# A change to a kernel

A Trainium2 kernel in Tile for eight cores. Each change is traced through the code before it is run; then its result is given, and at the end why.

## The inputs

From the reference program:

~~~python
D_MODEL = 1024
BATCH = 1
SEQ = 1024
DEPTH = 1
HEAD_DIM = 64
NSA_HEADS = 4
NSA_KV_HEADS = 1
NSA_GROUP = NSA_HEADS // NSA_KV_HEADS
CMP_BLOCK = 32
CMP_STRIDE = 16
SEL_BLOCK = 32
SEL_TOPK = 4
WINDOW = 512
FORCE_SCORE = 1.0e4
S5_WIDTH = 256
S5_GROUP = 16
S5_GROUPS = S5_WIDTH // S5_GROUP
S5_STATE = 64
SB_HEADS = 4
D_FF = 2048
CONV_WIDTH = 3
Q_BLOCK = 128
NORM_EPS = 1e-6
NEG_INF = -1e30
N_BRANCHES = 3
NSA_Q = NSA_HEADS * HEAD_DIM
NSA_KV = NSA_KV_HEADS * HEAD_DIM
SB_WIDTH = SB_HEADS * HEAD_DIM
OFF_NSA_Q = 0
OFF_CMP = OFF_NSA_Q + NSA_Q
OFF_SEL = OFF_CMP + 2 * NSA_KV
OFF_WIN = OFF_SEL + 2 * NSA_KV
OFF_NSA_G = OFF_WIN + 2 * NSA_KV
OFF_S5 = OFF_NSA_G + NSA_HEADS * 3
OFF_SB = OFF_S5 + S5_WIDTH
OFF_MG = OFF_SB + 3 * SB_WIDTH
IN_COLS = OFF_MG + N_BRANCHES * D_MODEL
kernel_name = 'hybrid_nsa_s5_stickbreak_convffn'
~~~

The reference program's inputs, by name, type and shape, before any split over the cores:

~~~text
x: bfloat16 [1, 1024, 1024]
norm_mix: bfloat16 [1, 1024]
w_in: bfloat16 [1, 1024, 4748]
nsa_q_gain: bfloat16 [1, 64]
nsa_k_gain: bfloat16 [1, 3, 64]
cmp_pe: bfloat16 [1, 32, 64]
cmp_wk: bfloat16 [1, 1, 32, 64, 64]
cmp_wv: bfloat16 [1, 1, 32, 64, 64]
s5_a_re: bfloat16 [1, 16, 64]
s5_a_im: bfloat16 [1, 16, 64]
s5_log_dt: bfloat16 [1, 16]
s5_b_re: bfloat16 [1, 16, 64, 16]
s5_b_im: bfloat16 [1, 16, 64, 16]
s5_c_re: bfloat16 [1, 16, 16, 64]
s5_c_im: bfloat16 [1, 16, 16, 64]
s5_d: bfloat16 [1, 16, 16]
s5_w_glu: bfloat16 [1, 256, 256]
w_br_nsa: bfloat16 [1, 256, 1024]
w_br_s5: bfloat16 [1, 256, 1024]
w_br_sb: bfloat16 [1, 256, 1024]
w_out: bfloat16 [1, 1024, 1024]
norm_ffn: bfloat16 [1, 1024]
w_up: bfloat16 [1, 1024, 4096]
conv_w: bfloat16 [1, 3, 4096]
conv_b: bfloat16 [1, 4096]
w_down: bfloat16 [1, 2048, 1024]
~~~

## The kernel

This version passes the check below. Parts that the changes do not touch are left out, as marked.

~~~python
import math
import numpy as np
import ml_dtypes
import concourse.bass as bass
import concourse.tile as tile
from concourse.libnrt import (PhysicalAddress, crosses_d2d, dma_engine_bitmask_d2d, dma_engine_full_bitmask,
                              logical_to_physical_core_id)
from concourse import mybir
from concourse.kernels.custom_comms.mesh import tile_mesh_alltoall_device
F32 = mybir.dt.float32
BF = mybir.dt.bfloat16
AF = mybir.ActivationFunctionType
OP = mybir.AluOpType
AX = mybir.AxisListType
NEG = -1e30
GROUPS = [list(range(8))]
MAGIC = 12582912.0
EPS = 1e-6
SLOPES = [2.0 ** (-2.0 * (i + 1)) for i in range(4)]
PAY = 102
def input_shard_spec():
    g = (None, ("core_a", "core_b", "hbm"), None)
    g4 = (None, ("core_a", "core_b", "hbm"), None, None)
    return {
        "s5_a_re": g, "s5_a_im": g, "s5_log_dt": (None, ("core_a", "core_b", "hbm")),
        "s5_b_re": g4, "s5_b_im": g4, "s5_c_re": g4, "s5_c_im": g4, "s5_d": g,
    }
# ... lines 28 to 95 left out
def kernel(tc, ins, outs):
    nc = tc.nc
    V, S, G, T = nc.vector, nc.scalar, nc.gpsimd, nc.tensor
# ... lines 99 to 109 left out
    with ExitStack() as es:
        cp = es.enter_context(tc.tile_pool(name="const", bufs=1))
        wst = es.enter_context(tc.tile_pool(name="wst", bufs=5))
        pp = es.enter_context(tc.tile_pool(name="psum", bufs=7, space=bass.MemoryType.PSUM))
        pacc = es.enter_context(tc.tile_pool(name="pacc", bufs=1, space=bass.MemoryType.PSUM))
        def chunk(shape, name):
            return wst.tile(shape, BF, name=name, tag="w")
        def ps(shape, dt=F32, name="ps"):
            return pp.tile(shape, dt, name=name, tag="ps")
        cur = {}
        KEEP = {"cb", "ptf", "gT", "cwT", "hTw", "epst", "onef", "xo", "xh", "Gt", "send", "recv", "oaT"}
        def c1(shape, dt=F32, name=None, tag=None):
            return (cp if name in KEEP else cur["c"]).tile(shape, dt, name=name, **({"tag": tag} if tag else {}))
        def w1(shape, dt=F32, name=None, bufs=None):
            return cur["w"].tile(shape, dt, name=name, tag=name, **({"bufs": bufs} if bufs else {}))
        done = set()
        def need(*names):
            while not all(n in done for n in names):
                yield
        def weave(*gens):
            gens = [g if isinstance(g, tuple) else (g, 1) for g in gens]
            while gens:
                for e in list(gens):
                    for _ in range(e[1]):
                        if next(e[0], gens) is gens:
                            gens.remove(e)
                            break
        pending, loaded = [], []
        def after(later, earlier, sync=False):
            tc.add_manual_dep(later.ins, earlier.ins.name, mybir.DependencyInfo(
                mybir.DependencyClass.Sync if sync else mybir.DependencyClass.NoSync, mybir.DependencyReason.DATA), reason="order")
        def act(out, in_, func, **kw):
            i = S.activation(out, in_, func, **kw)
            after(i, loaded[-1])
            pending.append(i)
        def table(set_name):
            ld = S.preload_act_table_set(set_name)
            for i in pending + loaded[-1:]:
                after(ld, i)
            pending.clear()
            loaded.append(ld)
        mix = ExitStack()
        cur["c"] = mix.enter_context(tc.tile_pool(name="mix", bufs=1))
        cur["w"] = mix.enter_context(tc.tile_pool(name="mixw", bufs=2))
        x = ins["x"]
        wr = ins["w_in"][0].rearrange("(k p) c -> p k c", p=128)
        cb = c1([128, cbc.shape[1]], BF, "cb")
        cf = c1([128, cfc.shape[1]], F32, "cf")
# ... lines 158 to 163 left out
        s5cn = c1([32, 2, 64], BF, "s5cn")
        g3 = c1([128, 4, 64], BF, "g3")
        ptf = c1([128, ptab.shape[2]], F32, "ptf")
        ptb = c1([128, 256], BF, "ptb")
# ... lines 168 to 170 left out
        A = c1([128, 512], BF, "sbA")
        G.memset(A[:], 0.0)
        pf = pacc.tile([128, 512], F32, name="pf", tag="acc")
        def keep_warm(n, tile):
            for _ in range(n):
                T.matmul(tile[:], A[:, 0:128], A[:], start=True, stop=True)
        keep_warm(8, pf)
        table("natural_log_exp_and_others")
        nc.sync.dma_start(out=cb[:, 0:128], in_=d_cb[:, 0:128])
        nc.sync.dma_start(out=xo[:], in_=x[0, bass.ds(128 * pid, 128), :])
        nc.sync.dma_start(out=xh[:], in_=x[0, bass.ds(xrow, 2), :])
        S.dma_start(out=nrm[0:8, :], in_=ins["norm_mix"][0].rearrange("(k p) -> k p", p=128))
        S.dma_start(out=nrm[8:16, :], in_=ins["norm_ffn"][0].rearrange("(k p) -> k p", p=128))
        nc.sync.dma_start(out=wA[:, :, 0:320], in_=wr[:, :, 0:320])
        nc.sync.dma_start(out=wA[:, :, 320:652], in_=wr[:, :, 320:652])
        nc.sync.dma_start(out=cf[:], in_=d_cf[:, :])
        nc.sync.dma_start(out=wB[:, :, 0:512], in_=wr[:, :, 652:1164])
        nc.sync.dma_start(out=wB[:, :, 512:1024], in_=wr[:, :, 1164:1676])
        S.dma_start(out=g3[:, 0, :], in_=ins["nsa_q_gain"][0:1, :].to_broadcast([128, 64]))
        S.dma_start(out=g3[:, 1:4, :].rearrange("p j d -> p (j d)"),
                    in_=ins["nsa_k_gain"][0].rearrange("j d -> (j d)").unsqueeze(0).to_broadcast([128, 192]))
        S.dma_start(out=s5p[:, 0:1], in_=ins["s5_a_re"][0].rearrange("g p -> (g p)").unsqueeze(1))
        S.dma_start(out=s5p[:, 1:2], in_=ins["s5_a_im"][0].rearrange("g p -> (g p)").unsqueeze(1))
        for g in range(2):
            S.dma_start(out=s5p[64 * g:64 * g + 64, 2:3], in_=ins["s5_log_dt"][0:1, g:g + 1].to_broadcast([64, 1]))
        ident = cb[:, 0:128]
        ident4 = ident.unsqueeze(1).to_broadcast([128, 4, 128])
# ... lines 198 to 201 left out
        identf = cf[:, 0:128]
        G.dma_start(out=s5b[:, 0, :], in_=ins["s5_b_re"][0].rearrange("g p c -> (g p) c"))
        G.dma_start(out=s5b[:, 1, :], in_=ins["s5_b_im"][0].rearrange("g p c -> (g p) c"))
        G.dma_start(out=s5cn[:, 0, :], in_=ins["s5_c_re"][0].rearrange("g c p -> (g c) p"))
        G.dma_start(out=s5cn[:, 1, :], in_=ins["s5_c_im"][0].rearrange("g c p -> (g c) p"))
        for t_ in range(4):
            G.dma_start(out=s5d[32 * t_:32 * t_ + 32, :], in_=ins["s5_d"][0].rearrange("g c -> (g c)").unsqueeze(1))
        cbias = ptf[:, 0:256].rearrange("p (h n) -> p h n", h=4)
        cok, selV, selC, selX, hmask = ptf[:, 256:320], ptf[:, 320:352], ptf[:, 352:384], ptf[:, 384:416], ptf[:, 416:546]
# ... lines 211 to 215 left out
        Qwin = c1([128, 512], BF, "Qwin")
        wk2 = c1([128, 32, 64], BF, "wk2")
        wv2 = c1([128, 16, 64], BF, "wv2")
        pe3 = c1([16, 128], BF, "pe3")
# ... lines 220 to 227 left out
        def part(*shape):
            n = math.prod(shape)
            off[0] += n
            v = front[:, off[0] - n:off[0]]
            names = "abcd"[:len(shape)]
            return v.rearrange("p (" + " ".join(names) + ") -> p " + " ".join(names), **dict(zip(names, shape)))
        sab, mine, nat, qk, hg, hlo = part(8, 256), part(4, 128), part(3, 128), part(2, 256), part(8, 130), part(8, 128)
        un = front[:, off[0]:off[0] + 256]
        G.memset(sab[:], 0.0)
        VV = c1([128, 12, 2, 65], BF, "VV")
        VVl = c1([128, 5, 2, 65], BF, "VVl")
        def rsq(out, in_, scale, p=128):
            act(out, in_, AF.Ln, bias=epst[0:p, :], scale=scale)
            act(out, out, AF.Exp, scale=-0.5)
        gT = c1([128, 16], F32, "gT")
        cwT = c1([128, 128], F32, "cwT")
        peT = c1([64, 32], BF, "peT")
        gq = c1([128, 3, 64], F32, "gq")
        peT3 = c1([128, 16], BF, "peT3")
        hTw = c1([128, 8, 130], BF, "hTw")
        U = c1([128, 256], BF, "U")
        shared = {}
        gb = gT[:, 0:8].unsqueeze(2)
        p_ = ps([128, 16], BF)
# ... lines 252 to 254 left out
        rs = c1([128, 2], F32, "rs")
        jk = w1([128, 1024], BF, "sbe")
        S.activation(jk[:], xo[:], AF.Square, accum_out=ss[:, 0:1])
        xt = [ps([128, 4, 128], BF) for _ in range(2)]
# ... lines 259 to 263 left out
        for j in range(2):
            k4 = slice(4 * j, 4 * j + 4)
            xf = w1([128, 4, 128], F32, "kct")
            V.tensor_tensor(xf[:], xt[j][:], gT[:, k4].unsqueeze(2).to_broadcast([128, 4, 128]), OP.mult)
            S.copy(hg[:, k4, 2:130], xf[:])
            V.tensor_tensor(hlo[:, k4], xf[:], hg[:, k4, 2:130], OP.subtract)
        V.tensor_tensor(hg[:, :, 0:2], xt2[:], gb.to_broadcast([128, 8, 2]), OP.mult)
        jk = w1([128, 1024], BF, "sbe")
        S.activation(jk[0:2, :], xh[:], AF.Square, accum_out=ss[0:2, 1:2])
        rsq(rs[:, 0:1], ss[:, 0:1], 1.0 / 1024)
        rsq(rs[0:2, 1:2], ss[0:2, 1:2], 1.0 / 1024, p=2)
        r1 = rs[:, 0:1]
        def tok(lhs_w, w0, w1_, lo=False):
            p_ = ps([128, w1_ - w0])
            for k in range(8):
                T.matmul(p_[:], hg[:, k, 2:130], lhs_w[:, k, w0:w1_], start=k == 0, stop=k == 7 and not lo)
            if lo:
                for k in range(8):
                    T.matmul(p_[:], hlo[:, k], lhs_w[:, k, w0:w1_], start=False, stop=k == 7)
            return p_
        qf = c1([128, 268], F32, "qf")
        keep_warm(4, pf)
        p1 = tok(wA, 0, 320, True)
        kcf = c1([128, 64], F32, "kcf")
        V.tensor_scalar(kcf[:], p1[:, 256:320], r1, None, OP.mult)
        V.tensor_copy(nat[:, 0, 0:64], kcf[:])
        V.tensor_tensor(nat[:, 0, 64:128], kcf[:], nat[:, 0, 0:64], OP.subtract)
        p2 = tok(wA, 320, 652)
        kv = p2[:, 64:320].rearrange("p (a b d) -> p a b d", a=2, b=2)
        kf = c1([128, 2, 64], F32, "kf")
        V.tensor_scalar(kf[:], kv[:, :, 0], r1, None, OP.mult)
        k2s = c1([128, 2], F32, "k2s")
        for i in range(2):
            jk2 = w1([128, 64], F32, "jk2", bufs=1)
            V.scalar_tensor_tensor(jk2[:], kf[:, i], 1.0, kf[:, i], OP.mult, OP.mult, accum_out=k2s[:, i:i + 1])
        rsq(k2s[:], k2s[:], 1.0 / 64)
        S.activation(nat[:, 2].rearrange("p (a d) -> p a d", a=2), p2[:, 0:64].unsqueeze(1).to_broadcast([128, 2, 64]), AF.Copy, scale=r1)
        S.activation(mine[:, 3].rearrange("p (a d) -> p a d", a=2), kv[:, :, 1], AF.Copy, scale=r1)
        V.tensor_tensor(nat[:, 1].rearrange("p (a d) -> p a d", a=2), kf[:], k2s[:].unsqueeze(2).to_broadcast([128, 2, 64]), OP.mult)
        p_ = ps([128, 3, 128], BF)
# ... lines 304 to 320 left out
            T.transpose(pq_[:, h], qk[:, 0, 64 * h:64 * h + 64], ident)
        for h in range(4):
            T.transpose(pk_[:, h], qk[:, 1, 64 * h:64 * h + 64], ident)
        S.activation(sab[:, :, 0:64].rearrange("p (h q) d -> p h q d", q=2),
                     p4[:, 256:512].rearrange("p (h d) -> p h d", h=4).unsqueeze(2).to_broadcast([128, 4, 2, 64]), AF.Copy, scale=r1)
        for q_ in range(2):
            V.tensor_copy(sab[0:64].rearrange("p (h q) f -> p h q f", q=2)[:, :, q_, 192:256],
                          pq_[:].rearrange("p h (i q) -> p h i q", q=2)[:, :, :, q_])
        sent2 = V.tensor_copy(sab[0:64].rearrange("p (h q) f -> p h q f", q=2)[:, :, :, 64:192],
                              pk_[:].unsqueeze(2).to_broadcast([64, 4, 2, 128]))
        V.tensor_scalar(qf[:, 0:256], p1[:, 0:256], r1, None, OP.mult)
        V.tensor_scalar(qf[:, 256:268], p2[:, 320:332], r1, None, OP.mult)
        done.add("q")
        held = []
        def hold(behind, **kw):
            held.append(nc.sync.dma_start(**kw))
            after(held[-1], behind, sync=True)
        hold(sent1, out=wk2[0:64], in_=ins["cmp_wk"][0, 0].rearrange("l d e -> d l e"))
        nc.sync.dma_start(out=pe2[:], in_=ins["cmp_pe"][0])
        nc.sync.dma_start(out=pe3[:], in_=ins["cmp_pe"][0].rearrange("(a b) d -> a (b d)", b=2))
        nc.sync.dma_start(out=wv2[:], in_=ins["cmp_wv"][0, 0].rearrange("(a b) d e -> (b d) a e", b=2))
        hold(sent2, out=cb[:, 128:], in_=d_cb[:, 128:])
        nc.sync.dma_start(out=ptb[:], in_=d_pbt[bass.ds(pid, 1), :, :].rearrange("o p f -> (o p) f"))
        nc.sync.dma_start(out=ptf[:], in_=d_ptab[bass.ds(pid, 1), :, :].rearrange("o p f -> (o p) f"))
        nc.sync.dma_start(out=Qwin[0:64, :], in_=d_qw[:, :])
        nc.sync.dma_start(out=KWl[0:64, :], in_=d_paug[bass.ds(pid, 1), :, :].rearrange("o p f -> (o p) f"))
        nc.sync.dma_start(out=Ksel[64:128, :], in_=d_ks[:, :])
        nc.sync.dma_start(out=Qsel[64:128, :], in_=d_qs[:, :])
        wmg = []
        for b in range(3):
            t = chunk([128, 8, 1024], f"wmg{b}")
            nc.sync.dma_start(out=t[:], in_=wr[:, :, 1676 + 1024 * b:2700 + 1024 * b])
            wmg.append(t)
            if b == 0:
                nc.sync.dma_start(out=cwn[0:96, :], in_=ins["conv_w"][0].rearrange("k (m p) -> (k m) p", p=128))
                nc.sync.dma_start(out=cwn[96:128, :], in_=ins["conv_b"][0].rearrange("(m p) -> m p", p=128))
        wbrg = chunk([128, 8, 1024], "wbr")
        wbr = wbrg[:, 0:6].rearrange("p (b k) c -> p b k c", b=3)
        wglu = wbrg[:, 6:8].rearrange("p a (b e) -> p (a b) e", e=256)
        for t_ in range(4):
            nc.sync.dma_start(out=wglu[32 * t_:32 * t_ + 32], in_=ins["s5_w_glu"][0].rearrange("(r c) e -> c r e", c=32))
        for b, nme in enumerate(("w_br_nsa", "w_br_s5", "w_br_sb")):
            nc.sync.dma_start(out=wbr[:, b], in_=ins[nme][0].rearrange("(k p) c -> p k c", p=128))
        wup = []
        wupr = ins["w_up"][0].rearrange("(k p) (v c) -> p k v c", p=128, v=2)
        KC2 = c1([128, 8, 128], BF, "KC2")
        KB = c1([128, 8, 128], BF, "KB")
        VCU = c1([128, 8, 128], BF, "VCU")
        VB = c1([128, 8, 128], BF, "VB")
        rab = c1([128, 8, 256], BF, "rab")
        ag = [KC2, KB, VCU, VB]
        with tc.collective(replica_groups=GROUPS, shared_outs=[t[:] for t in ag] + [rab[:]], sems=2) as cc:
            n1 = sum(cc.remote_dma_broadcast_einops(t[:], mine[:, i], remote_sem=cc.sems[0], repeat="R p f -> S p R f") for i, t in enumerate(ag))
# ... lines 374 to 381 left out
        are, aim = sf[:, 0:1], sf[:, 1:2]
        ph = c1([128, 2, 262], F32, "ph")
        sinT, cosT = ph[:, 0], ph[:, 1]
        E = c1([128, 5], F32, "E")
        PR = c1([128, 5], F32, "PR")
        PI = c1([128, 5], F32, "PI")
# ... lines 388 to 390 left out
        D = c1([128, 2, 5, 16], F32, "D")
        W = c1([128, 2, 4, 16], F32, "W")
        t5 = c1([128, 4, 5, 16], F32, "t5")
        CA = c1([128, 2, 8, 2, 16], BF, "CA")
        BP = c1([128, 2, 7, 2, 16], BF, "BP")
        WX = c1([128, 2, 4, 2, 16], BF, "WX")
# ... lines 397 to 400 left out
        def s5_small():
# ... lines 402 to 413 left out
            for i in range(2):
                rr = w1([128, 262], F32, "f512", bufs=1)
                V.tensor_scalar(rr[:], ph[:, i], MAGIC, MAGIC, OP.add, OP.subtract)
                V.tensor_tensor(ph[:, i], ph[:, i], rr[:], OP.subtract)
# ... lines 418 to 447 left out
            def products(vr, vi, n):
                sh = [128, n, 16]
                a = lambda v: v[:, 0:n].unsqueeze(2).to_broadcast(sh)
                b = lambda v: v.unsqueeze(1).to_broadcast(sh)
                for j, (u_, v_) in enumerate(((PR, vr), (PI, vi), (PR, vi), (PI, vr))):
                    G.tensor_tensor(t5[:, j, 0:n], a(u_), b(v_), OP.mult)
# ... lines 454 to 471 left out
        def s5_setup():
            yield from need("s5s")
            yield
            W1 = c1([128, 2, 128], BF, "W1")
            p_ = ps([128, 2, 128], BF)
            for i in range(2):
                T.transpose(p_[:, i], WX[:, i].rearrange("p t g c -> p (t g c)"), ident)
            V.tensor_copy(W1[:], p_[:])
            yield
            CAf = CA[:].rearrange("p i t g c -> p i (t g c)")
            BPf = BP[:].rearrange("p i t g c -> p i (t g c)")
            p_ = ps([128, 128])
            for t_ in range(4):
                for i in range(2):
                    o = 32 * (3 - t_)
                    T.matmul(p_[:], BPf[:, i, o:o + 128], CAf[:, i, o:o + 128], start=t_ == 0 and i == 0, stop=t_ == 3 and i == 1)
            dv = c1([128, 1], F32, "dv")
            G.tensor_copy(dv[:], s5d[:])
            TP = c1([128, 128], BF, "TP")
            V.scalar_tensor_tensor(TP[:], identf, dv[:], p_[:], OP.mult, OP.add)
            shared.update(W1=W1, CAf=CAf, TP=TP)
            done.add("s5p")
        ppe = c1([64, 2], F32, "ppe")
        Vsb = c1([128, 8, 2, 64], BF, "Vsb")
        gts = c1([128, 4, 3], F32, "gts")
        def prep():
            V.tensor_copy(wk2[64:128], wk2[0:64])
            p_ = ps([128, 48], BF)
            T.transpose(p_[0:64, 0:32], pe2[:], ident[0:32, 0:32])
            T.transpose(p_[:, 32:48], pe3[:], ident[0:16, 0:16])
            S.copy(peT[:], p_[0:64, 0:32])
            S.copy(peT3[:], p_[:, 32:48])
            yield
            p_ = ps([64, 2])
            for l in range(32):
                T.matmul(p_[:, 0:1], wk2[0:64, l], peT[:, l:l + 1], start=l == 0, stop=l == 31)
            for a in range(16):
                T.matmul(p_[:, 1:2], wv2[:, a], peT3[:, a:a + 1], start=a == 0, stop=a == 15)
            V.tensor_copy(ppe[:], p_[:])
            done.add("pe")
            yield
            p_ = ps([128, 130])
            T.matmul(p_[:, 2:130], rs[:, 0:1].to_broadcast([128, 128]), identf, start=True, stop=True)
            T.matmul(p_[:, 0:2], rs[0:2, 1:2].to_broadcast([2, 128]), identf[0:2, 0:2], start=True, stop=True)
            Rw = c1([128, 130], F32, "Rw")
            V.tensor_copy(Rw[:], p_[:])
            V.tensor_tensor(hTw[:], hg[:], Rw[:].unsqueeze(1).to_broadcast([128, 8, 130]), OP.mult)
            done.add("win")
        def gathered():
            V.tensor_copy(Ksel[0:64, :], KB[0:64].rearrange("p r t -> p (r t)"))
            V.tensor_copy(Kwin[64:128, 512:1536], KB[64:128].rearrange("p r t -> p (r t)"))
            V.tensor_copy(KWl[64:128, :], Kwin[64:128, bass.ds(128 * pid, 640)])
            done.add("kc")
            done.add("K")
            S.copy(VV[:, 4:12, :, 0:64], VB[:].rearrange("p r (b d) -> p r b d", b=2))
            G.tensor_copy(VVl[:], VV[:, bass.ds(pid, 5)])
            yield
            S.copy(Vsb[:], rab[:, :, 0:64].unsqueeze(2).to_broadcast([128, 8, 2, 64]))
            done.add("sb")
            done.add("V0")
            shared["pta"] = c1([128, 16, 512], BF, "pta", tag="hT")
            done.add("V")
            vf = VCU[:].rearrange("p r t -> p (r t)")
            V.tensor_copy(vf[64:128, 0:1023], vf[0:64, 1:1024])
            for t_ in range(4):
                V.tensor_copy(U[32 * t_:32 * t_ + 32].rearrange("p (r j) -> p r j", r=8),
                              rab[64:96, :, 64:192].rearrange("p r (j t) -> p r j t", t=4)[:, :, :, t_])
            done.add("U")
# ... lines 540 to 544 left out
        def branch(Q, rowp, natural, own, ownmask, ttiles, vsrc, gi, nm):
            mx = c1([128, 4, 3], F32, "mx" + nm)
            ns = len(natural)
            for h in range(4):
                for i, (rhs, m) in enumerate(natural):
                    p_ = ps([128, 512])
                    if m is not None:
                        T.matmul(p_[:, 0:128], ident, m, start=True, stop=False, skip_group_check=True)
                    T.matmul(p_[:], Q[:, 128 * h:128 * h + 128], rhs, start=m is None, stop=True, skip_group_check=True)
                    V.tensor_reduce(mx[:, h, i:i + 1], p_[:], AX.X, OP.max)
                    yield
            p_ = ps([128, 4, 128])
            for h in range(4):
                T.matmul(p_[:, h], Q[:, 128 * h:128 * h + 128], own, start=True, stop=False)
                T.matmul(p_[:, h], ident, ownmask, start=False, stop=True)
            V.tensor_reduce(mx[:, :, ns:ns + 1].rearrange("p h o -> p (h o)"), p_[:], AX.X, OP.max)
            done.add(nm + "max")
            yield
            m4 = c1([128, 4], F32, "m4" + nm)
            V.tensor_reduce(m4[:], mx[:, :, 0:ns + 1], AX.X, OP.max, negate=True)
            dg = w1([128, 4, 128], BF, "dg", bufs=1)
            V.tensor_tensor(dg[:], ident.unsqueeze(1).to_broadcast([128, 4, 128]), m4[:].unsqueeze(2).to_broadcast([128, 4, 128]), OP.mult)
            yield
            p_ = ps([1, 512])
            T.matmul(p_[:], ones[:, 0:1], dg[:].rearrange("p h q -> p (h q)"), start=True, stop=True)
            V.tensor_copy(Q[rowp:rowp + 1, :], p_[:])
            yield
            yield from need("V")
            pts = []
            pta = shared["pta"][:, 0:5] if nm == "w" else shared["pta"][:, 5:14]
            for i, (lhs, m) in enumerate(ttiles):
                p_ = ps([128, 512])
                T.matmul(p_[:], lhs, Q[:], start=True, stop=m is None)
                if m is not None:
                    T.matmul(p_[:], m, ident4, start=False, stop=True)
                pt = pta[:, i]
                act(pt, p_[:], AF.Exp)
                pts.append(pt)
                yield
            po = ps([128, 4, 65])
            for i, pt in enumerate(pts):
                for h in range(4):
                    T.matmul(po[:, h], pt[:, 128 * h:128 * h + 128], vsrc[i], start=i == 0 and h == 0, stop=i == len(pts) - 1 and h == 3,
                             skip_group_check=True)
            yield
            rd = c1([128, 4], F32, "rd" + nm)
            V.reciprocal(rd[:].unsqueeze(2), po[:, :, 64:65])
            V.tensor_tensor(rd[:], rd[:], gts[:, :, gi], OP.mult)
            ob = w1([128, 4, 64], F32, "t256", bufs=1)
            V.tensor_tensor(ob[:], po[:, :, 0:64], rd[:].unsqueeze(2).to_broadcast([128, 4, 64]), OP.mult)
            shared["ob" + nm] = ob
            if nm == "w":
                yield from need("oacc")
                V.tensor_tensor(oacc[:], oacc[:], ob[:], OP.add)
        def nsa_q():
            yield from need("q")
            pq = qf
            for j in range(3):
                after(V.tensor_tensor(gq[:, j], g3[:, 0], g3[:, 1 + j], OP.mult), sent2)
            V.tensor_scalar(gq[:], gq[:], 0.125, None, OP.mult)
            qsq = w1([128, 256], F32, "t256", bufs=1)
            S.activation(qsq[:], pq[:, 0:256], AF.Square)
            qss = c1([128, 4], F32, "qss")
            V.tensor_reduce(qss[:], qsq[:].rearrange("p (h d) -> p h d", h=4), AX.X, OP.add)
            rsq(qss[:], qss[:], 1.0 / 64)
            yield
            qn = c1([128, 4, 64], F32, "qn")
            V.tensor_tensor(qn[:], pq[:, 0:256].rearrange("p (h d) -> p h d", h=4), qss[:].unsqueeze(2).to_broadcast([128, 4, 64]), OP.mult)
            V.tensor_scalar(gts[:].rearrange("p a b -> p (a b)"), pq[:, 256:268], -1.0, 80.0, OP.mult, OP.min)
            act(gts[:], gts[:], AF.Exp)
            q3 = c1([128, 4, 2, 64], BF, "q3", tag="t6")
            qc = c1([128, 4, 64], F32, "qc", tag="t5")
            bc4 = lambda j: gq[:, j:j + 1].to_broadcast([128, 4, 64])
            V.tensor_tensor(qc[:], qn[:], bc4(0), OP.mult)
            G.tensor_tensor(q3[:, :, 1], qn[:], bc4(2), OP.mult)
            G.tensor_tensor(q3[:, :, 0], qn[:], bc4(1), OP.mult)
            yield
            QC = c1([64, 512], F32, "QC")
            p_ = ps([64, 512])
            for h in range(4):
                T.transpose(p_[:, 128 * h:128 * h + 128], qc[:, h], identf)
            S.copy(QC[:], p_[:])
            shared["QC"] = QC
            G.tensor_scalar(gts[:], gts[:], 1.0, None, OP.add)
            V.reciprocal(gts[:], gts[:])
            yield
            p_ = ps([128, 512], BF)
            for h in range(4):
                T.transpose(p_[:, 128 * h:128 * h + 128], q3[:, h].rearrange("p a d -> p (a d)"), ident)
            V.tensor_copy(Qwin[64:128, :], p_[64:128, :])
            V.tensor_copy(Qsel[0:64, :], p_[0:64, :])
            done.add("Q")
        def nsa_c():
            yield from need("kc", "pe")
            kcr = KC2[:].rearrange("p r (n b) -> p b (r n)", b=16)
            vcr = VCU[:].rearrange("p r (n b) -> p b (r n)", b=16)
            pk = ps([64, 64])
            for l in range(32):
                T.matmul(pk[:, 0:63], wk2[:, l], kcr[:, l % 16, l // 16:l // 16 + 63], start=l == 0, stop=l == 31)
            kcs = c1([64, 64], F32, "kcs")
            G.memset(kcs[:], 0.0)
            V.tensor_scalar(kcs[:, 0:63], pk[:, 0:63], ppe[:, 0:1], None, OP.add)
            yield
            jk2 = w1([64, 64], F32, "jk2", bufs=1)
            V.tensor_tensor(jk2[:], kcs[:], kcs[:], OP.mult)
            pn = ps([64, 64])
            T.matmul(pn[:], onef[0:64, 0:1].to_broadcast([64, 64]), jk2[:], start=True, stop=True)
            yield
            kss = c1([64, 64], F32, "kss")
            rsq(kss[:], pn[:], 1.0 / 64, p=64)
            KC = c1([64, 64], F32, "KC")
            V.tensor_tensor(KC[:], kcs[:], kss[:], OP.mult)
            yield from need("Q")
            QC = shared["QC"]
            pcs = ps([128, 4, 64])
            for h in range(4):
                T.matmul(pcs[:, h], QC[:, 128 * h:128 * h + 128], KC[:], start=True, stop=True)
            cs = c1([128, 4, 64], F32, "cs", tag="t5")
            V.tensor_tensor(cs[:], pcs[:], cbias, OP.add)
# ... lines 664 to 673 left out
            V.tensor_tensor(cs[:], cs[:], cok.unsqueeze(1).to_broadcast([128, 4, 64]), OP.mult)
            pcb = c1([128, 4, 64], BF, "pcb")
            G.tensor_copy(pcb[:], cs[:])
            yield
            P = c1([128, 66], F32, "P")
# ... lines 679 to 684 left out
            sc = c1([128, 36], F32, "sc")
            G.memset(sc[:, 32:36], -2.0)
            V.tensor_tensor(sc[:, 0:32], imp[:], selV, OP.mult)
            V.tensor_tensor(sc[:, 0:32], sc[:, 0:32], selC, OP.add)
            yield
            m8 = c1([128, 8], F32, "m8")
            V.max(m8[:], sc[:])
            V.memset(m8[:, 4:8], -2.0)
            sc2 = c1([128, 36], F32, "sc2")
            V.match_replace(sc2[:], m8[:], sc[:], -5.0)
            V.tensor_tensor(sc2[:, 0:32], sc2[:, 0:32], sc[:, 0:32], OP.is_equal)
            smk = c1([128, 32], BF, "smk")
            V.scalar_tensor_tensor(smk[:], sc2[:, 0:32], NEG, selX, OP.mult, OP.add)
            yield
            yield
            p_ = ps([32, 128], BF)
            T.transpose(p_[:], smk[:], ident)
            V.tensor_copy(Qsel[64:96, :].rearrange("p (h q) -> p h q", h=4), p_[:].unsqueeze(1).to_broadcast([32, 4, 128]))
            done.add("sel")
            yield
            yield from need("U")
            pvv = ps([64, 64])
            for a in range(16):
                T.matmul(pvv[:, 0:63], wv2[:, a], vcr[:, 2 * a % 16, a // 8:a // 8 + 63], start=a == 0, stop=a == 15)
            vcT = c1([64, 64], BF, "vcT")
            G.memset(vcT[:], 0.0)
            V.tensor_scalar(vcT[:, 0:63], pvv[:, 0:63], ppe[:, 1:2], None, OP.add)
            p_ = ps([64, 64], BF)
            T.transpose(p_[:], vcT[:], ident[0:64, 0:64])
            vcmp = c1([64, 64], BF, "vcmp")
            V.tensor_copy(vcmp[:], p_[:])
            yield
            p_ = ps([64, 4, 128], BF)
            for h in range(4):
                T.transpose(p_[:, h], pcb[:, h], ident)
            pcT = c1([64, 4, 128], BF, "pcT", tag="t6")
            S.copy(pcT[:], p_[:])
            yield
            poc = ps([128, 4, 64])
            for h in range(4):
                T.matmul(poc[:, h], pcT[:, h], vcmp[:], start=True, stop=True)
            V.tensor_tensor(oacc[:], poc[:], gts[:, :, 0:1].to_broadcast([128, 4, 64]), OP.mult)
            done.add("oacc")
        def nsa_w():
            yield from need("K", "Q")
            for _ in branch(Qwin, 0, [(KWl[:, 0:512], mw0)], KWl[:, 512:640], mown_w,
                            [(KWl[:, 128 * i:128 * i + 128], mw0 if i == 0 else (mown_w if i == 4 else None)) for i in range(5)],
                            [VVl[:, i, 1] for i in range(5)], 2, "w"):
                yield
            done.add("w")
        def nsa_s():
            yield from need("K", "Q", "U")
            V.tensor_copy(Kown[0:64, :], Ksel[0:64, bass.ds(128 * pid, 128)])
            V.tensor_copy(Kown[96:128, :], Ksel[96:128, bass.ds(128 * pid, 128)])
            yield from need("sel")
            for _ in branch(Qsel, 96, [(Ksel[:, 0:512], None), (Ksel[:, 512:1024], None)], Kown[:], mown_s,
                            [(Ksel[:, 128 * i:128 * i + 128], None) for i in range(8)] + [(Kown[:], mown_s)],
                            [VV[:, 4 + i, 0] for i in range(8)] + [VVl[:, 4, 0]], 1, "s"):
                yield
            yield from need("w")
            oab = c1([128, 256], BF, "oab")
            V.tensor_tensor(oab[:].rearrange("p (h d) -> p h d", h=4), oacc[:], shared["obs"][:], OP.add)
            p_ = ps([128, 2, 128], BF)
            for i in range(2):
                T.transpose(p_[:, i], oab[:, 128 * i:128 * i + 128], ident)
            V.tensor_copy(oaT[:, :, 2:130], p_[:])
            V.tensor_copy(send[:, :, 98:102].rearrange("p s (a b) -> p s a b", a=2),
                          oaT[:, :, 128:130].unsqueeze(1).to_broadcast([128, 8, 2, 2]))
        sps = {}
        def sb1():
            yield from need("sb")
            for kt in range(7, -1, -1):
                c0 = 128 * (kt // 2)
                N = 512 - c0
                p_ = ps([128, 512])
                T.matmul(p_[:, 0:N], rab[0:64, kt, 64:192], rab[0:64, kt // 2 * 2:8, 192:256], start=True, stop=True)
                e = w1([128, 512], F32, "sbe")
                S.activation(e[:, 0:N], p_[:, 0:N], AF.Abs)
                act(e[:, 0:N], e[:, 0:N], AF.Exp, scale=-1.0)
                act(e[:, 0:N], e[:, 0:N], AF.Ln, bias=onef[:])
                yield
                sp = c1([128, N], BF, f"sp{kt}")
                V.scalar_tensor_tensor(sp[:, 0:N], p_[:, 0:N], 0.0, e[:, 0:N], OP.max, OP.add)
                V.tensor_tensor(sp[:, 0:128], sp[:, 0:128], ptb[:, 128 * (kt % 2):128 * (kt % 2) + 128], OP.mult)
                sps[kt] = sp
                done.add(f"sp{kt}")
                yield
        def sb2():
            pos = pacc.tile([128, 512], F32, name="pos", tag="acc")
            def second(kt):
                c0 = 128 * (kt // 2)
                N = 512 - c0
                p_ = ps([128, 512])
                T.matmul(p_[:, 0:N], rab[0:64, kt, 64:192], rab[0:64, kt // 2 * 2:8, 192:256], start=True, stop=False)
                if kt < 7:
                    T.matmul(p_[:, 0:N], nones, A[:, c0:512], start=False, stop=False)
                T.matmul(p_[:, 0:N], tri, sps[kt][:, 0:N], start=False, stop=True)
                if kt > 0:
                    V.tensor_tensor(A[:, c0:512], A[:, c0:512], sps[kt][:, 0:N], OP.add)
                w = w1([128, 512], BF, "sw")
                act(w[:, 0:N], p_[:, 0:N], AF.Exp)
                yield
                V.scalar_tensor_tensor(w[:, 0:128], w[:, 0:128], 1.0, ptb[:, 128 * (kt % 2):128 * (kt % 2) + 128], OP.min, OP.mult)
                if N > 128:
                    V.tensor_scalar(w[:, 128:N], w[:, 128:N], 1.0, None, OP.min)
                T.matmul(pos[:, c0:512], Vsb[:, kt].rearrange("p a d -> p (a d)"), w[:, 0:N], start=kt == 7, stop=kt == 0, skip_group_check=True)
            yield from need("V0")
            for kt in range(7, -1, -1):
                yield from need(f"sp{kt}")
                yield from second(kt)
                yield
            posr = pos[:].rearrange("p (s i) -> p s i", s=8)
            S.copy(send[:, :, 34:98], posr)
            S.copy(send[:, 1:8, 33:34], posr[:, 0:7, 63:64])
        def s5_main():
            yield from need("U", "s5p")
            W1, CAf, TP = (shared[k] for k in ("W1", "CAf", "TP"))
            pv = ps([128, 2, 256])
            for i in range(2):
                T.matmul(pv[:, i], W1[:, i], U[:], start=True, stop=True)
            ta = c1([128, 2, 256], F32, "s5ta", tag="t1")
            tb_ = c1([128, 2, 256], F32, "s5tb", tag="t2")
            cj, sj = cosT[:, 1:257], sinT[:, 1:257]
            V.tensor_tensor(ta[:], pv[:], cj.unsqueeze(1).to_broadcast([128, 2, 256]), OP.mult)
            V.tensor_tensor(tb_[:], pv[:], sj.unsqueeze(1).to_broadcast([128, 2, 256]), OP.mult)
            yield
            G.tensor_tensor(ta[:, 0], ta[:, 0], tb_[:, 1], OP.add)
            G.tensor_tensor(ta[:, 1], ta[:, 1], tb_[:, 0], OP.subtract)
            yield
            ww = c1([128, 2, 257], F32, "ww", tag="t3")
            V.memset(ww[:, :, 0:1], 0.0)
            for i in range(2):
                V.tensor_tensor_scan(ww[:, i, 1:257], E[:, 4:5].to_broadcast([128, 256]), ta[:, i], 0.0, OP.mult, OP.add)
                yield
            cj, sj = cosT[:, 0:256], sinT[:, 0:256]
            G.tensor_tensor(ta[:], ww[:, :, 0:256], cj.unsqueeze(1).to_broadcast([128, 2, 256]), OP.mult)
            V.tensor_tensor(tb_[:], ww[:, :, 0:256], sj.unsqueeze(1).to_broadcast([128, 2, 256]), OP.mult)
            yield
            SS = c1([128, 2, 256], BF, "SS")
            V.tensor_tensor(SS[:, 0], ta[:, 0], tb_[:, 1], OP.subtract)
            V.tensor_tensor(SS[:, 1], ta[:, 1], tb_[:, 0], OP.add)
            yield
            yield
            py = ps([128, 256])
            T.matmul(py[:], TP[:], U[:], start=True, stop=False)
            for i in range(2):
                T.matmul(py[:], CAf[:, i, 128:256], SS[:, i], start=False, stop=i == 1)
            ysb = c1([128, 256], F32, "ysb")
            V.tensor_copy(ysb[:], py[:])
            shared["ysb"] = ysb
        Gt = c1([128, 8, 3, 130], BF, "Gt")
        def gates(bs):
            yield from need("win", "Q")
            for b in bs:
                if b == 1:
                    yield from need("smax")
                for d0 in (0, 3, 6):
                    nd = min(3, 8 - d0)
                    p_ = ps([128, 3, 130])
                    for d in range(nd):
                        dt = d0 + d
                        for k in range(8):
                            T.matmul(p_[:, d], wmg[b][:, k, 128 * dt:128 * dt + 128], hTw[:, k], start=k == 0, stop=k == 7)
                    S.copy(Gt[:, d0:d0 + nd, b], p_[:, 0:nd])
                    yield
        def misc():
            yield from need("sel")
            p_ = ps([128, 128], BF)
            T.transpose(p_[:], cwn[:], ident)
            V.tensor_copy(cwT[:], p_[:])
            yield
        gq_, gs_ = nsa_q(), s5_small()
        for g_ in (gq_, gq_, gs_, gs_):
            next(g_)
        weave(prep(), gathered(), gq_, nsa_c(), nsa_s(), nsa_w(), (sb1(), 2), (sb2(), 2), gs_, s5_setup(), s5_main(), gates((0, 1)), misc())
        wout = chunk([128, 8, 1024], "wout")
        nc.sync.dma_start(out=wout[:], in_=ins["w_out"][0].rearrange("(k p) c -> p k c", p=128))
        for j in range(3):
            t = chunk([128, 8, 2, 512], f"wup{j}")
            for v in range(2):
                nc.sync.dma_start(out=t[:, :, v, :], in_=wupr[:, :, v, 512 * j:512 * j + 512])
            wup.append(t)
        table("gelu_apprx_tanh_and_others")
        act(send[:, :, 1:33], shared["ysb"][:].rearrange("p (s j) -> p s j", s=8), AF.Gelu_apprx_tanh)
        V.tensor_copy(send[:, 1:8, 0:1], send[:, 0:7, 32:33])
        tile_mesh_alltoall_device(tc, recv[:], send[:], replica_groups=GROUPS)
        weave(gates((2,)))
        for b in range(3):
            act(Gt[:, :, b], Gt[:, :, b], AF.Tanh, scale=0.5)
            V.tensor_scalar(Gt[:, :, b], Gt[:, :, b], 1.0, None, OP.add)
        pw = [ps([128, 3, 130]) for _ in range(3)]
        for dt in range(8):
            cs_ = slice(128 * dt, 128 * dt + 128)
            p_ = pw[dt // 3][:, dt % 3]
            T.matmul(p_[:, 0:2], xh[:, cs_], shift[0:2, 2:4], start=dt % 3 == 0, stop=False, skip_group_check=True)
            T.matmul(p_, xo[:, cs_], shift, start=False, stop=False, skip_group_check=True)
        mix.close()
        cur["c"] = es.enter_context(tc.tile_pool(name="post", bufs=1, reuse_waits="tile"))
        cur["w"] = es.enter_context(tc.tile_pool(name="postw", bufs=2, reuse_waits="tile"))
# ... lines 884 to 888 left out
        wdn = []
        wdr = ins["w_down"][0].rearrange("(k p) c -> p k c", p=128)
        for j in range(2):
            t = c1([128, 8, 1024], BF, f"wdn{j}")
# ... lines 893 to 897 left out
        for d_ in late:
            after(d_, got, sync=True)
        ocT = c1([128, 2, 65, 2], BF, "ocT")
        rv = recv[:, :, 33:98].rearrange("p (a e b) i -> p a e i b", a=2, e=2)
# ... lines 902 to 905 left out
        YD = c1([128, 8, 4, 33], BF, "YD")
# ... lines 907 to 913 left out
        def merge(dt, bs):
            for b in bs:
                for k in range(2):
                    T.matmul(pm[dt][:, b], wbr[:, b, k, 128 * dt:128 * dt + 128], brs[b][:, k], start=k == 0, stop=k == 1)
# ... lines 918 to 927 left out
        for m in range(2):
            ze = w1([128, 132], F32, "ze")
            act(ze[:], pz[m][:, 0], AF.Tanh, scale=0.5)
            V.tensor_scalar(ze[:], ze[:], 0.5, 0.5, OP.mult, OP.add)
            V.tensor_tensor(obT[:, m].rearrange("p (j t) -> p t j", t=4), ze[:].rearrange("p (t j) -> p t j", t=4),
                            pz[m][:, 1].rearrange("p (t j) -> p t j", t=4), OP.mult)
        MT = c1([128, 8, 130], BF, "MT")
        def w_out(k):
            for dt in range(8):
                T.matmul(pw[dt // 3][:, dt % 3], wout[:, k, 128 * dt:128 * dt + 128], MT[:, k], start=False, stop=k == 7, skip_group_check=True)
        for dt in range(8):
            if dt < 2:
                merge(dt, (1,))
            else:
                pm.append(ps([128, 3, 130]))
                merge(dt, (0, 2, 1))
            p_ = pm[dt]
            tm = w1([128, 3, 130], BF, "tm", bufs=3)
            S.copy(tm[:], p_[:])
            V.tensor_tensor(tm[:], tm[:], Gt[:, dt], OP.mult)
# ... lines 948 to 977 left out
        def up(i):
# ... lines 979 to 981 left out
            for v in range(2):
                for k in range(8):
                    T.matmul(p_[:, v], wup[j][:, k, v, 128 * r:128 * r + 128], h2[:, k], start=k == 0, stop=k == 7)
            cv = w1([128, 2, 128], F32, "cv", bufs=4)
            uv = w1([128, 130], F32, "uv", bufs=4)
            ut = w1([128, 128], F32, "ut", bufs=4)
            gl = w1([128, 128], F32, "gl", bufs=4)
            u2 = w1([128, 128], F32, "u2", bufs=2)
            S.activation(cv[:, 0], p_[:, 0, 2:130], AF.Identity, scale=tap(2, i), bias=tap(3, i))
            mode = "pqpv"[i % 4]
            if mode == "v":
                S.activation(cv[:, 1], p_[:, 1, 2:130], AF.Identity, scale=tap(2, m), bias=tap(3, m))
            else:
                S.copy(uv[:], p_[:, 1])
                G.tensor_scalar(cv[:, 1], uv[:, 0:128], tap(0, m), tap(3, m), OP.mult, OP.add)
                if mode == "q":
                    S.activation(ut[:], p_[:, 1, 1:129], AF.Copy, scale=tap(1, m))
                    S.activation(u2[:], p_[:, 1, 2:130], AF.Copy, scale=tap(2, m))
                else:
                    G.tensor_scalar(ut[:], uv[:, 1:129], tap(1, m), None, OP.mult)
                G.tensor_tensor(cv[:, 1], cv[:, 1], ut[:], OP.add)
# ... lines 1003 to 1010 left out
        def glu(i, cv, uv, gl, mode):
            act(gl[:], cv[:, 0], AF.Gelu_apprx_tanh)
            if mode == "p":
                V.scalar_tensor_tensor(cv[:, 1], uv[:, 2:130], tap(2, 16 + i), cv[:, 1], OP.mult, OP.add)
            V.tensor_tensor(gv[:, i], gl[:], cv[:, 1], OP.mult)
# ... lines 1016 to 1067 left out
~~~

## The check

Each version is built for the chip and then run in the instruction-level simulator with its race detector on. The run must end, and the outputs must be finite and agree with the reference within bounds. A version can fail by a data race, a semaphore race, a deadlock, NaN or inf, wrong values, a read of memory that it has not written, or a refusal by the build. The simulator fills memory that was never written with NaN and refuses most reads of bytes that still belong to an earlier tile. Tile gives a tile its slot at its first write; tiles of one tag take their slots in the order in which the code first writes them, while other ready work may be reordered; a deadlock over slots is found when the kernel is built. The race detector takes semaphore waits and drains, with what follows from them, as order. Queue order serves between TensorE's matmuls and transposes, except in the row-tile case below; on another engine it does not order a compute instruction's write after an earlier compute instruction's read, whatever the distance. It also counts as data races, when nothing orders them, two engines on one PSUM bank and 32-partition quadrant, reads included; two matmuls from different row tiles of one tiling mode into one bank and quadrant; and two Pool instructions in which different Q7 cores both read or both write the same 16 partitions, the cores being counted from each operand's start partition. A wait on an engine's compute instruction covers its earlier compute instructions. Most reads of SBUF or PSUM bytes last written under another tensor's name are refused, padding included.

## Change 1, to the kernel above

~~~diff
--- before.py
+++ after.py
@@ -282,6 +282,9 @@
                     T.matmul(p_[:], hlo[:, k], lhs_w[:, k, w0:w1_], start=False, stop=k == 7)
             return p_
         qf = c1([128, 268], F32, "qf")
+        g3f = c1([128, 4, 64], F32, "g3f")
+        G.tensor_scalar(g3f[:], g3[:], 0.125, None, OP.mult)
+        G.tensor_tensor(gq[:], g3f[:, 1:4], g3[:, 0:1].to_broadcast([128, 3, 64]), OP.mult)
         keep_warm(4, pf)
         p1 = tok(wA, 0, 320, True)
         kcf = c1([128, 64], F32, "kcf")
@@ -336,6 +339,7 @@
             held.append(nc.sync.dma_start(**kw))
             after(held[-1], behind, sync=True)
         hold(sent1, out=wk2[0:64], in_=ins["cmp_wk"][0, 0].rearrange("l d e -> d l e"))
+        nc.sync.dma_start(out=wk2[64:128], in_=ins["cmp_wk"][0, 0].rearrange("l d e -> d l e"))
         nc.sync.dma_start(out=pe2[:], in_=ins["cmp_pe"][0])
         nc.sync.dma_start(out=pe3[:], in_=ins["cmp_pe"][0].rearrange("(a b) d -> a (b d)", b=2))
         nc.sync.dma_start(out=wv2[:], in_=ins["cmp_wv"][0, 0].rearrange("(a b) d e -> (b d) a e", b=2))
@@ -495,7 +499,6 @@
         Vsb = c1([128, 8, 2, 64], BF, "Vsb")
         gts = c1([128, 4, 3], F32, "gts")
         def prep():
-            V.tensor_copy(wk2[64:128], wk2[0:64])
             p_ = ps([128, 48], BF)
             T.transpose(p_[0:64, 0:32], pe2[:], ident[0:32, 0:32])
             T.transpose(p_[:, 32:48], pe3[:], ident[0:16, 0:16])
@@ -509,6 +512,7 @@
                 T.matmul(p_[:, 1:2], wv2[:, a], peT3[:, a:a + 1], start=a == 0, stop=a == 15)
             V.tensor_copy(ppe[:], p_[:])
             done.add("pe")
+        def window():
             yield
             p_ = ps([128, 130])
             T.matmul(p_[:, 2:130], rs[:, 0:1].to_broadcast([128, 128]), identf, start=True, stop=True)
@@ -599,9 +603,6 @@
         def nsa_q():
             yield from need("q")
             pq = qf
-            for j in range(3):
-                after(V.tensor_tensor(gq[:, j], g3[:, 0], g3[:, 1 + j], OP.mult), sent2)
-            V.tensor_scalar(gq[:], gq[:], 0.125, None, OP.mult)
             qsq = w1([128, 256], F32, "t256", bufs=1)
             S.activation(qsq[:], pq[:, 0:256], AF.Square)
             qss = c1([128, 4], F32, "qss")
@@ -637,7 +638,6 @@
         def nsa_c():
             yield from need("kc", "pe")
             kcr = KC2[:].rearrange("p r (n b) -> p b (r n)", b=16)
-            vcr = VCU[:].rearrange("p r (n b) -> p b (r n)", b=16)
             pk = ps([64, 64])
             for l in range(32):
                 T.matmul(pk[:, 0:63], wk2[:, l], kcr[:, l % 16, l // 16:l // 16 + 63], start=l == 0, stop=l == 31)
@@ -700,9 +700,12 @@
             p_ = ps([32, 128], BF)
             T.transpose(p_[:], smk[:], ident)
             V.tensor_copy(Qsel[64:96, :].rearrange("p (h q) -> p h q", h=4), p_[:].unsqueeze(1).to_broadcast([32, 4, 128]))
+            shared["pcb"] = pcb
             done.add("sel")
-            yield
-            yield from need("U")
+        def nsa_v():
+            yield from need("U", "sel")
+            vcr = VCU[:].rearrange("p r (n b) -> p b (r n)", b=16)
+            pcb = shared["pcb"]
             pvv = ps([64, 64])
             for a in range(16):
                 T.matmul(pvv[:, 0:63], wv2[:, a], vcr[:, 2 * a % 16, a // 8:a // 8 + 63], start=a == 0, stop=a == 15)
@@ -853,10 +856,33 @@
             T.transpose(p_[:], cwn[:], ident)
             V.tensor_copy(cwT[:], p_[:])
             yield
+        def focus(chain, n, *fill):
+            fill, at = [g if isinstance(g, tuple) else (g, 1) for g in fill], 0
+            live = True
+            while live or fill:
+                live = live and next(chain, None) != "end"
+                for _ in range(n if live else len(fill)):
+                    if not fill:
+                        break
+                    at %= len(fill)
+                    for _ in range(fill[at][1]):
+                        if next(fill[at][0], fill) is fill:
+                            fill.pop(at)
+                            at -= 1
+                            break
+                    at += 1
+        def chain():
+            yield from gq_
+            yield from nsa_c()
+            yield from nsa_s()
+            yield "end"
         gq_, gs_ = nsa_q(), s5_small()
         for g_ in (gq_, gq_, gs_, gs_):
             next(g_)
-        weave(prep(), gathered(), gq_, nsa_c(), nsa_s(), nsa_w(), (sb1(), 2), (sb2(), 2), gs_, s5_setup(), s5_main(), gates((0, 1)), misc())
+        for g_ in (gq_, gathered(), gq_, prep(), window()):
+            for _ in range(1 if g_ is gq_ else 9):
+                next(g_, None)
+        focus(chain(), 2, nsa_w(), (sb1(), 2), (sb2(), 2), gates((0, 1)), gs_, nsa_v(), s5_setup(), s5_main(), misc())
         wout = chunk([128, 8, 1024], "wout")
         nc.sync.dma_start(out=wout[:], in_=ins["w_out"][0].rearrange("(k p) c -> p k c", p=128))
         for j in range(3):
~~~

### Trace

1. Hunks in order.
 - A new tile `g3f` (F32 [128,4,64], 1 KiB per partition, mix pool). Two Pool instructions now build `gq`.
 - A second sync DMA loads `wk2[64:128]`.
 - The Vector copy `wk2[64:128] <- wk2[0:64]` goes.
 - `prep` is split; its tail becomes `window`.
 - The three Vector products and the scaling of `gq`, with their manual edges to `sent2`, go.
 - `vcr` moves and `pcb` passes through `shared`.
 - The tail of `nsa_c` becomes `nsa_v`.
 - `weave` gives way to `focus`, with `chain` as the favoured generator. This changes code order, and so may change first-write order in tags that several generators share: `ps` (7), `t256` (1), `dg` (1), `t5`.

2. `gq` on Pool. `G.tensor_scalar(g3f[:], g3[:], 0.125, ...)` reads all four rows of `g3`. Two DMAs fill them, `g3[:, 0, :]` and `g3[:, 1:4, :]`, and both are printed earlier. All operands are SBUF, which Pool may access. `gq` and `g3` are allocated above this point. Does the second Pool instruction read `g3f` across cores? Both operands start at partition 0 and span 128, so core k reads only what core k wrote. The value is 0.125·k·q, as before up to the point of scaling, and 0.125 is a power of two. The removed edges to `sent2` only ordered Vector work. Nothing wrong here.

3. `wk2`. The new DMA uses the same source pattern and the other 64 partitions. The readers are `wk2[0:64, l]` in `prep` and `wk2[:, l]` in `nsa_c`. The removed copy was the only other writer of the upper half, and the dependency tracking sees the DMA instead. It is a plain 64-partition transfer, legal on sync. Closed by `out=wk2[64:128]` standing before `prep`.

4. The prologue. `gq_` has three yields: after `rsq(qss...)`, after the `q3` products, and after the reciprocal of `gts`. Two nexts come in the first loop. In the second loop the first visit reaches the third yield, and the second visit finishes with `done.add("Q")`. `gathered()` has one yield, so nine nexts complete it: "kc", "K", "sb", "V0", "V" and "U" are all set. `prep()` sets "pe" and `window()` sets "win". `yield from gq_` on an exhausted generator returns at once, so `chain` starts in `nsa_c`.

5. `nsa_v` waits on "U" and "sel". `shared["pcb"] = pcb` stands just before `done.add("sel")`, so the name exists when read. `vcr` views `VCU` after `gathered` has written the shift, so its source is complete.

6. Does `focus` terminate in Python? `chain` ends with "end", after which `live` is False and each pass gives `len(fill)` visits. `nsa_s` needs "w"; `nsa_w` needs "oacc"; `nsa_v` sets it after "sel"; `nsa_c` sets "sel" inside `chain` before `nsa_s`. Each need is met by a generator that still runs, so tracing finishes. That says nothing yet about slots.

7. Slots of tag `t256`. `w1` passes `tag=name`, and `ob = w1([128, 4, 64], F32, "t256", bufs=1)` has one slot for both branches; `qsq` used it earlier. Two later tiles compete: ob of "w" and ob of "s". Their last readers are:
 - ob "w": `V.tensor_tensor(oacc[:], oacc[:], ob[:], OP.add)`, after `need("oacc")`.
 - ob "s": `V.tensor_tensor(oab..., oacc[:], shared["obs"][:], OP.add)`, after `need("w")`.
 With "w" written first, its reader needs only `oacc` from `nsa_v`, the slot frees, and "s" follows. The question is which is written first under `focus`.

8. Count for `nsa_w`. Its branch has one `natural` entry, so 4 yields for the heads, then 1 after the own maximum, 1 after `dg`, 1 after the Q row, 5 for `ttiles` and 1 after `po`: 13 yields. ob "w" is written on its 14th visit.

9. Count for `chain`. `nsa_c` shows yields after `kcs`, after `pn`, after `pcb`, after `sc`, and two after `smk`: 6. Lines 664 to 673 and 679 to 684 are left out; call their yields h. The "sel" step is then step 7+h, and it runs straight into `nsa_s`, because "K", "Q", "U" and "sel" are done. Branch "s" yields 8 + 1 + 1 + 1 + 9 + 1 = 21 times. ob "s" is written on the 22nd step counted from step 7+h, which is step 28+h.

10. Visits given to `nsa_w` by then. Each pass gives `chain` one step and then `n` = 2 fill visits. Before step 28+h there have been 2(27+h) = 54+2h visits. With nine fills `nsa_w` takes visits 1, 10, 19, 28, 37, 46, 55: six within the first 54.

11. Fills that finish shorten the round, so test that. `nsa_v` and `misc` wait for "sel" at step 7+h. `gates` stops after three yields until "smax", at step 15+h. `sb1` has 16 yields at 2 per visit, so it stays for about nine rounds, and `sb2` as long. `s5_main` waits for `s5_setup`, which waits for `gs_` (partly left out). Take h = 3 and let the three S5 generators vanish at once, an extreme case: 6 remain, and 60 visits give 10 to `nsa_w`. After "sel", `nsa_v` and `misc` leave after a few visits, and `gates` leaves after "smax". Even with those departures, early rounds of six and later rounds of five or four leave the count near 11 or 12, still below 14. With the S5 fills really present it is nearer 7 or 8. So ob "s" is written first in code order.

12. Consequence. Tiles of one tag are first written in code order, so ob "w" must wait for the release of ob "s". That release needs the `oab` addition. The addition reads `oacc` after `need("w")`, so in code order it follows the `nsa_w` addition into `oacc`, a real read-after-write. The `nsa_w` addition reads ob "w". The cycle is: ob "w" write → release of ob "s" → `oab` → `oacc` with "w" added → ob "w" write. No reordering of ready work breaks it, since every edge is a data or slot edge.

13. Was this order safe before? Under `weave` each generator stepped once per round and `nsa_s` idled until "sel", so `nsa_w` had its 14 steps well before 21 more yields of branch "s" were over. Order "w", "s" has no cycle, which agrees with the passing version.

14. Remaining places. `dg` (bufs=1) is read only by its own branch's matmul, so either order drains. `pta` uses slices 0:5 and 5:14, which are disjoint. For tag `t5` the order against `s5_small` depends on left-out lines, so no finding rests there. `sb1` runs ahead of `sb2` in each round, so `sps` is ready. The `po` tile of "w" would also hold a PSUM slot while stuck, which only adds to the blockage.

15. Weighing. The operands, the DMA and the hand-over of `pcb` hold up. The one fault is the single `t256` slot under the new code order. It does not depend on timing, and slot cycles are met while the kernel is built, before any value exists. What could save the version is a hidden yield count in `nsa_c` far larger than 16 omitted lines suggest. The forecast is a deadlock over the slot of `ob`.

Verdict before the run: it deadlocks (chance of passing: 5 in 100).

### Result

The version deadlocked.

~~~text
concourse.bass_interp.DeadlockException: Deadlock detected!
Tile t256_1238 (needed by I-1239, InstTensorTensor from kernel.py::598) is waiting for a slot of tag 't256' (without tag= or offset=, a tile's tag is its name) of pool 'mixw' (bufs=1); all of that tag's slots are held by t256_1146.
Tile wup2_1265 (needed by I-1266, InstDMACopy from kernel.py::891) is waiting for a slot of tag 'w' of pool 'wst' (bufs=5); all of that tag's slots are held by wbr_383, wmg2_381, wout_1257, wup0_1259, wup1_1262.
If the tiles on a line above must be live at the same time, raise bufs= for their tag or give some of them another tag.
Core 0, ins I-1240, InstTensorTensor from kernel.py::602 deadlocked waiting for instruction I-1239, InstTensorTensor from kernel.py::598 to complete in instruction I-1240
Core 0, ins I-1245, InstTensorTensor from kernel.py::749 deadlocked waiting for instruction I-1240, InstTensorTensor from kernel.py::602 to complete in instruction I-1245
Core 0, ins I-1247, InstMatmult from kernel.py::752 deadlocked waiting for instruction I-1245, InstTensorTensor from kernel.py::749 to complete in instruction I-1247
Core 0, ins I-1248, InstMatmult from kernel.py::752 deadlocked waiting for instruction I-1245, InstTensorTensor from kernel.py::749 to complete in instruction I-1248
Core 0, ins I-1248, InstMatmult from kernel.py::752 deadlocked waiting for instruction I-1247, InstMatmult from kernel.py::752 to start in instruction I-1248
Core 0, ins I-1249, InstTensorCopy from kernel.py::753 deadlocked waiting for instruction I-1247, InstMatmult from kernel.py::752 to complete in instruction I-1249
Core 0, ins I-1249, InstTensorCopy from kernel.py::753 deadlocked waiting for instruction I-1248, InstMatmult from kernel.py::752 to complete in instruction I-1249
Core 0, ins I-1250, InstTensorCopy from kernel.py::754 deadlocked waiting for instruction I-1249, InstTensorCopy from kernel.py::753 to complete in instruction I-1250
[cut]
~~~

## Trying a fix

Step 12 already found this cycle. I-1239 at line 598 writes `ob` of "w", t256_1238, and waits for t256_1146, `ob` of "s"; I-1240 and I-1245 are the two additions. The "wup2" line reads as a knock-on, and the message is cut. A repair can restore the order w, s; waiting for "w" before `rd` does so without more SBUF.

~~~diff
--- before.py
+++ after.py
@@ -592,4 +592,6 @@
                              skip_group_check=True)
             yield
+            if nm == "s":
+                yield from need("w")
             rd = c1([128, 4], F32, "rd" + nm)
             V.reciprocal(rd[:].unsqueeze(2), po[:, :, 64:65])
~~~

`nsa_w` is a fill and needs only "oacc" from `nsa_v`, so "w" is set while `chain` yields. Then `ob` of "w" is written and read before `ob` of "s". The fills keep their cyclic order. The new risk is that `po` of "s" holds one of seven "ps" slots longer; the printed generators keep about three more across yields. A second fault behind the first, in left-out lines or in the later first writes, remains possible but less likely. Chance of passing: 83 in 100.

The patched version passed the check.

The run confirms that the cycle over the slot of `ob` is gone and that no fault hid behind it; the patched version was not run on a chip. "keep about three more across yields" is too high: during the wait the printed generators show at most two, `po` of "w" and, while `sb1` still runs, its `p_`. The patch cures the fault and gives up writing the tail of branch "s" before "w" ends. `dg` still has one slot for both branches.

## Why change 1 failed

The rule that decides is the check's: tiles of one tag are first written in the order in which the code writes them. A slot then frees only after the last reader of its earlier tile, whatever that reader waits for. Before the change `weave` gave each generator its visits every round while `nsa_s` idled until "sel", so "w" wrote and released its `ob` first.

On a chip. The build stops while the instructions are being ordered, so no program exists and nothing reaches a chip.

The trace in hindsight. The forecast was right, by the true cause. Steps 7 and 12 decided it, and the message confirms the order that steps 10 and 11 estimated. Step 11's bound, "near 11 or 12, still below 14", is false on recount. In its extreme case (h = 3, no S5 fills) `sb1` and `sb2` leave on their ninth visit and `gates` on the tenth round, so `nsa_w` is then alone and has its 14th visit as the 53rd of the 60. That case would have put "w" first, so the order depended on how long the S5 fills stay, and it is the message that settles it. The patched version no longer depends on that count.

Step 15 names a large hidden yield count in `nsa_c` as what could save the version. That is too narrow, since by the recount S5 fills that end early could do it with h = 3. Step 13's "each generator stepped once per round" is false of `sb1` and `sb2`, which `weave` stepped twice; `nsa_w` and `nsa_s` were stepped once, so its order holds.

Step 14's doubt over tag `t5` is not named in the message, and the patched version passed with that tag untouched.

To carry over. When generators that share a tag with fewer slots than tiles are re-interleaved, count which writes its tile first, and check whether that tile's last reader depends on the later tile's work.
